# A change to a kernel

A Trainium2 kernel in raw Bass. Each change is traced through the code before it is run; then its result is given, and at the end why.

## The inputs

From the reference program:

~~~python
D_MODEL = 1024
BATCH = 1
SEQ = 256
DEPTH = 1
CTX_LEN = 256
GRID_W = 64
D_MIX = D_MODEL
RW_WIDTH = D_MIX // 2
RW_HEAD = 64
RW_HEADS = RW_WIDTH // RW_HEAD
DECAY_LORA = 64
AAA_LORA = 64
MLA_WIDTH = D_MIX - RW_WIDTH
MLA_HEADS = 8
QK_NOPE = 64
QK_ROPE = 32
QK_DIM = QK_NOPE + QK_ROPE
V_HEAD = MLA_WIDTH // MLA_HEADS
Q_LORA = 384
KV_LORA = 256
AXIS_DIM = QK_ROPE // 2
ROPE_THETA = 10000.0
Q_BLOCK = 128
NORM_EPS = 1e-6
LNX_EPS = 64e-5
ATTN_SCALE = QK_DIM ** -0.5
N_SHIFT = 3 * RW_WIDTH + 2 * DECAY_LORA + 2 * AAA_LORA
MLA_LAT = Q_LORA + KV_LORA + QK_ROPE
D_IN = N_SHIFT + RW_WIDTH + MLA_LAT + MLA_WIDTH
SPLITS = (N_SHIFT, N_SHIFT + RW_WIDTH, N_SHIFT + RW_WIDTH + MLA_LAT)
DEPTH_2 = 2
CHUNK = 64
N_META = 16
N_HEADS = 8
N_KV_HEADS = 2
HEAD_DIM = 128
KV_GROUP = N_HEADS // N_KV_HEADS
ATTN_WIDTH = N_HEADS * HEAD_DIM
IDX_HEADS = 8
IDX_DIM = 64
TOPK_MAX = 256
Q_BLOCK_2 = 64
RNN_WIDTH = D_MODEL
RNN_BLOCKS = 8
RNN_BLOCK_DIM = RNN_WIDTH // RNN_BLOCKS
def setup_inputs(seed=0):
    out = dict(first_inputs(seed))
    for name, value in second_inputs(seed + 1).items():
        if name != "x":
            out[name + "_2"] = value
    return out
def setup_inputs(seed=0):
    import zlib
    import numpy as np
    out = dict(_drawn_inputs(seed))
    spreads = {}
    factors = {'rw_w2': 7.85,
     'rw_a0': 3.393,
     'rw_kk': 3.256,
     'rw_ka': 3.158,
     'rw_lnx_g': 2.97,
     'rw_lnx_b': 4.525,
     'mla_q_norm_g': 8.0,
     'mla_kv_norm_g': 5.397,
     'mix_norm_g_2': 2.793,
     'q_norm_g_2': 8.0,
     'k_norm_g_2': 8.0,
     'rnn_ba_2': 8.0,
     'rnn_bx_2': 8.0,
     'conv_dw_b_2': 4.258,
     'conv_ln_g_2': 6.856,
     'conv_ln_b_2': 6.216,
     'ffn_norm_g_2': 4.344}
    for name, (base, spread) in spreads.items():
        noise = np.random.default_rng([zlib.crc32(name.encode()), seed]).standard_normal(out[name].shape)
        drawn = base * np.exp(spread * noise) if base else spread * noise
        out[name] = jnp.asarray(drawn.astype(out[name].dtype))
    for name, factor in factors.items():
        out[name] = (out[name] * factor).astype(out[name].dtype)
    return out
~~~

## The kernel

This version passes the check below. Parts that the changes do not touch are left out, as marked.

~~~python
from contextlib import ExitStack
import numpy as np
import concourse.bass as bass
from concourse import mybir
F32 = mybir.dt.float32
ALU = mybir.AluOpType
ACT = mybir.ActivationFunctionType
AX_X = mybir.AxisListType.X
P = 128
D = 1024
KD = D // P
TX = 256
T1 = 2 * TX
META = 16
# ... lines 15 to 17 left out
CH = 64
NCH = T1 // CH
# ... lines 20 to 44 left out
def key_tiles(t):
    return [(at, min(n, KEYS[t] - at)) for at, n in KT if at < KEYS[t]]
# ... lines 47 to 57 left out
def place(spec, name):
    at = 0
    for known, n in spec:
        if known == name:
            return at, n
        at += n
    raise KeyError(name)
def over(ap, n):
    return ap.unsqueeze(1).broadcast_to((ap.shape[0], n, ap.shape[1]))
def along(ap, n):
    return ap.unsqueeze(2).broadcast_to((ap.shape[0], ap.shape[1], n))
def build(nc, x_h, const0_h, const1_h, const2_h, param1_h, param2_h, meta_h, w1_h, w2_h, out_h):
    with ExitStack() as ctx:
        def sb(name, shape):
            return ctx.enter_context(nc.sbuf_tensor(name, shape, F32))
        def sem(name):
            return ctx.enter_context(nc.semaphore(name))
        PS = ctx.enter_context(nc.psum_tensor("PS", [P, 8, 512], F32))
        ring = sb("ring", [P, RING, SLOT])
# ... lines 77 to 80 left out
        H = sb("H", [P, KD, T2])
# ... lines 82 to 89 left out
        def cut(base, *shape):
            n = int(np.prod(shape))
            assert base + n <= ARENA, (base, n)
            return shaped(arena[:, base:base + n], *shape)
# ... lines 94 to 97 left out
        def const(buffer, spec, name, *shape):
            at, n = place(spec, name)
            return shaped(buffer[:, at:at + n], *(shape or (n,)))
        ident, ones = const(c0, CONST0, "ident"), const(c0, CONST0, "ones")
        def level_mask(d, l):
            i = 6 * d + l
            return H[:, i // 4, META + CH * (i % 4):META + CH * (i % 4) + CH]
        eye = H[:, 3, META:META + CH]
        blk, perm32 = const(cst, CONST1, "blk"), const(cst, CONST1, "perm32")
        mcos, msin = const(cst, CONST1, "mcos"), const(cst, CONST1, "msin")
        mask, lev = const(cst, CONST1, "mask", 2, 128), const(cst, CONST1, "lev", 6, CH)
# ... lines 109 to 126 left out
        BKF = cut(16640, 2, 4, NCH, 2, CH)
        low = cut(23808, 1024)
        KSS, KSC = cut(16640, 4, T1), cut(18688, 4, T1)
        YF = cut(30976, 2, 4, TX)
        USH = cut(30976, 4, T1)
        DT, GATES = cut(33024, 2, 4, 512), (cut(37120, 4, T1), cut(28928, 4, T1))
        WDIAG = cut(28928, 2, 4, P)
        TA, TB = (cut(33024 + i * 2048, 4, T1) for i in range(2))
        QM, KM, VM = cut(24832, 8, TX), cut(26880, 8, T1), cut(30976, 4, 512)
        PTM, PM, MT1 = cut(37120, 2, 4, TX), cut(10496, 4, 512), cut(10496, 3, 512)
        LSQ, LSK = cut(28928, 3, TX), cut(29696, 2, T1)
        lent = ring[:, :, :].rearrange("p a b -> p (a b)")
        def lend(i, *shape):
# ... lines 140 to 146 stand in the diff
        AR, EX = [cut(at, 2, 4, 2, CH) for at in (14592, 37120, 10496)], cut(7936, 2, 4, CH)
        SC, MOD, G1 = small(0, KD, 2), small(16, 24, 2), small(64, KD, 2)
        C0, KA1, PC = small(80, 14), small(96, 4), small(100, 2, 4, NCH)
        EPSN = small(252, 2)
        FM = small(168, KD)
        MNEG, MSUM, MRS = small(204, 16), small(220, 16), small(236, 16)
        cosa, sina, cosi, sini = (const(cst, CONST2, n) for n in ("cosa", "sina", "cosi", "sini"))
        adm = const(cst, CONST2, "adm", 3, T2)
        q2 = [{n: const(par2[:, l, :], PARAM2, n) for n, _ in PARAM2} for l in range(LAYERS)]
        conv_w = [const(par2[:, l, :], PARAM2, "conv_w", KD, 4) for l in range(LAYERS)]
        dw_w = [const(par2[:, l, :], PARAM2, "dw_w", KD, 31) for l in range(LAYERS)]
        NT = cut(0, KD, T2)
# ... lines 159 to 192 left out
        consts_in, consts1_in, params_in, x_in = (
            sem("consts_in"), sem("consts1_in"), sem("params_in"), sem("x_in"))
        slot_in = [sem(f"slot_in{i}") for i in range(RING)]
        tile_made, tile_kept = sem("tile_made"), sem("tile_kept")
        lora_in = sem("lora_in")
        c_sig, c_silu = sem("c_sig"), sem("c_silu")
        sq_ready, sums_ready, root_ready, mod_made = (
            sem("sq_ready"), sem("sums_ready"), sem("root_ready"), sem("mod_made"))
        h_ready = sem("h_ready")
        lat_sq, lat_sums, lat_root, lat_normed = (
            sem("lat_sq"), sem("lat_sums"), sem("lat_root"), sem("lat_normed"))
        mq_made, mq_kept, mk_made, mk_kept, mv_made, mv_kept = (
            sem("mq_made"), sem("mq_kept"), sem("mk_made"), sem("mk_kept"), sem("mv_made"), sem("mv_kept"))
        swap_made, roped = sem("swap_made"), sem("roped")
        ms_made, ms_max, ms_exp, mp_ready, mpt_made, mpt_kept, mo_made, mo_kept = (
            sem("ms_made"), sem("ms_max"), sem("ms_exp"), sem("mp_ready"), sem("mpt_made"),
            sem("mpt_kept"), sem("mo_made"), sem("mo_kept"))
        shifted, tanh_ready, bias_ready, lora_made, lora_kept = (
            sem("shifted"), sem("tanh_ready"), sem("bias_ready"), sem("lora_made"), sem("lora_kept"))
        dir_ready, gates_scaled = sem("dir_ready"), sem("gates_scaled")
        kk_sq, kk_sums, kk_var, kk_root = sem("kk_sq"), sem("kk_sums"), sem("kk_var"), sem("kk_root")
# ... lines 214 to 223 stand in the diff
        SPENT = 2 * list(SCAN_COUNTS.values())
        pn_in, pn_mean, pn_sq, pn_var, pn_root, rw_ready = (
            sem("pn_in"), sem("pn_mean"), sem("pn_sq"), sem("pn_var"), sem("pn_root"), sem("rw_ready"))
        x1_made, x1_kept = sem("x1_made"), sem("x1_kept")
        fn_sq, fn_sums, fn_root = sem("fn_sq"), sem("fn_sums"), sem("fn_root")
        def weights(n, *shape):
            return shaped(ring[:, n % RING, 0:int(np.prod(shape))], *shape)
        def slot_wait(pe, n):
            pe.wait_ge(slot_in[n % RING], 16 * (n // RING + 1))
        def halves(h):
            return slice(64 * h, 64 * h + 64)
        def by_chunk(ap):
            return ap.rearrange("p c (n t) -> p (c n) t", t=CH)
# ... lines 237 to 241 left out
        for i in range(14):
            WIN_TILES.append((P, T1, USH[:, i % 4, :], ACT.Copy))
        for i in range(4):
            WIN_TILES.append((P, TX, REST[:, i, :], ACT.Silu))
        for i in range(3):
            WIN_TILES.append((P, TX, REST[:, 4 + i, :], ACT.Copy))
        for i in range(2):
            WIN_TILES.append((P, T1, KVL[:, i, :], ACT.Copy))
        WIN_TILES.append((32, T1, KVL[64:96, 2, :], ACT.Copy))
        for i in range(4):
            WIN_TILES.append((P, TX, REST[:, 7 + i, :], ACT.Silu))
        def keep_mla(act, j):
# ... lines 254 to 257 left out
            nc.scalar.activation(PTM[:, h % 2, :, P * t:P * t + P],
                                 PS[:, 6 + j % 2, :].rearrange("p (s q) -> p s q", s=4),
                                 ACT.Copy).then_inc(mpt_kept, 1)
        def mla_product(pe, h):
# ... lines 262 to 264 left out
            else:
                pe.wait_ge(SCAN[h]["exps_made"], 1)
            for s in range(4):
                last = nc.tensor.matmul(PS[halves(h % 2), h % 2, 0:TX], VM[:, s, 64 * h:64 * h + 64],
                                        PTM[:, h % 2, s, :], start=s == 0, stop=s == 3)
            last.then_inc(mo_made, 1)
        def mla_out(dve, h):
            dve.wait_ge(mo_made, h + 1)
            o = REST[halves(h % 2), 7 + h // 2, :]
            nc.vector.tensor_tensor(o, o, PS[halves(h % 2), h % 2, 0:TX], ALU.mult).then_inc(mo_kept, 1)
        KSQ, RSK = cut(30136, 2, T2), cut(30680, 2, T2)
        consts2_in, params2_in, fm_ready, fn_added, mix_in, h_made = (
            sem("consts2_in"), sem("params2_in"), sem("fm_ready"), sem("fn_added"), sem("mix_in"), sem("h_made"))
        out_in = sem("out_in")
# ... lines 279 to 285 left out
        L = dict(zip(LAYER_COUNTS, zeroed))
# ... lines 287 to 298 left out
        def slot_free(sp, n):
            if n < WIN:
                sp.wait_ge(tile_made, n + 1)
            elif n < UQ:
                sp.wait_ge(tile_made, WIN + 2 * (n - WIN) + 2)
            elif n < WO1:
                sp.wait_ge(mv_made, 4)
            elif n < R1:
                sp.wait_ge(x1_made, 2 * (n - WO1) + 2)
            else:
# ... lines 309 to 318 left out
                elif FF_S <= i < DN_S:
                    sp.wait_ge(L["up_made"], B["up_made"] + 2 * ((i - FF_S) // 2) + 2)
                elif i >= DN_S:
# ... lines 322 to 330 left out
        def tensor_layers(pe, l):
# ... lines 332 to 372 left out
            for i in range(8):
# ... lines 374 to 379 left out
                if 2 <= i < 6:
# ... lines 381 to 387 left out
                    for j in range(4):
                        h = 4 * g + j
                        last = mm(PS[:, 4 + j, nk], QIb[halves(h % 2), h // 2, META + P * t:META + P * t + P],
                                  KIb[halves(h % 2), nk], start=True, stop=True)
# ... lines 392 to 399 left out
            for i in range(4):
                if i == 3:
                    pe.wait_ge(L["qk_read"], B["qk_read"] + 3)
                    pe.wait_ge(L["kept"], B["kept"] + V_M + 2)
                    for t, (at, n) in enumerate(KT):
                        for g in range(2):
                            last = nc.tensor.transpose(PS[0:n, 4 + t, P * g:P * g + P], VR[:, g, at:at + n], ident)
# ... lines 407 to 427 left out
            R = rounds(l)
            each = 12 // len(R)
            for r, (t, g) in enumerate(R):
# ... lines 431 to 437 left out
                project(GT_S + each * r, GT_M + 2 * each * r, NQ)
                pe.wait_ge(L["prob"], B["prob"] + r + 1)
                for j in range(4):
                    for s, (at, n) in enumerate(key_tiles(t)):
                        last = nc.tensor.transpose(PS[0:n, 4 + j, P * s:P * s + rows], SB[0:rows, j, at:at + n],
                                                   ident[0:rows, 0:rows])
                last.then_inc(L["pt_made"], 1)
                for i in range(1, each):
                    project(GT_S + each * r + i, GT_M + 2 * (each * r + i), NQ)
# ... lines 447 to 522 left out
        def scalar_layers(act, l):
# ... lines 524 to 552 left out
            for i in range(4):
                keep(QI_M + i, QIb[:, i, NQ], ACT.Copy)
            def swap_halves(out, src, n):
                for lo in range(0, src.shape[0], 2 * n):
                    a(out[lo:lo + n], src[lo + n:lo + 2 * n], ACT.Copy, scale=-1.0)
                    last = a(out[lo + n:lo + 2 * n], src[lo:lo + n], ACT.Copy)
                return last
            act.wait_ge(L["made"], B["made"] + KI_M + 1)
            a(WT, PS[64:72, KI_M % 4, NW], ACT.Copy)
            for h in range(2):
                last = a(KIb[halves(h), :], PS[0:64, KI_M % 4, NW], ACT.Copy)
# ... lines 564 to 567 left out
            for i in range(8):
                if i == 1:
                    act.wait_ge(L["wi_made"], B["wi_made"] + 1)
                    a(WI.rearrange("p t h -> p (t h)"), PS[:, 4, 0:16], ACT.Copy).then_inc(L["wi_kept"], 1)
# ... lines 572 to 577 left out
                for f in range(2):
                    m = CV_M + 2 * i + f
                    c = 2 * (i // 2) + f
                    if i % 2 == 0:
                        keep(m, CVA[:, c, 30:], ACT.Copy, nw=NW)
                    else:
                        keep(m, CVG[:, c, :], ACT.Sigmoid, nw=NW)
            for i in range(8):
                keep(Q_M + i, Qb[:, i, NQ], ACT.Copy)
            for i in range(2):
                keep(K_M + i, Kb[:, i, :], ACT.Copy, nw=NW)
# ... lines 589 to 592 left out
            for i in range(2):
                keep(V_M + i, VR[:, i, :], ACT.Copy, nw=NW)
            for i in range(8):
                if i == 7:
                    for t, (_, rows) in enumerate(KT):
                        act.wait_ge(L["v_turned"], B["v_turned"] + t + 1)
                        a(Vb[0:rows, t, :], PS[0:rows, 4 + t, 0:256], ACT.Copy).then_inc(L["v_kept"], 1)
                keep(XR_M + i, XR[:, i, 3:], ACT.Copy, nw=NW)
# ... lines 601 to 628 left out
            R = rounds(l)
            each = 2 * (12 // len(R))
            for r, (t, g) in enumerate(R):
# ... lines 632 to 640 left out
                for i in range(2):
                    keep(GT_M + each * r + i, GT[:, each * r + i, NQ], ACT.Sigmoid)
                act.wait_ge(L["pt_made"], B["pt_made"] + r + 1)
                for j in range(4):
                    h = 4 * g + j
                    whole = sum(n == P for _, n in key_tiles(t))
                    if whole:
                        last = a(PT[:, 0:whole, h, first:first + rows],
                                 PS[:, 4 + j, 0:P * whole].rearrange("p (s q) -> p s q", q=P), ACT.Copy)
                    for s, (_, n) in enumerate(key_tiles(t)):
                        if n < P:
                            last = a(PT[0:n, s, h, first:first + rows], PS[0:n, 4 + j, P * s:P * s + rows], ACT.Copy)
# ... lines 653 to 660 left out
                for i in range(2, each):
                    keep(GT_M + each * r + i, GT[:, each * r + i, NQ], ACT.Sigmoid)
            for h in range(8):
                act.wait_ge(L["o_made"], B["o_made"] + h + 1)
                a(AT[:, h, NQ], PS[:, 4 + h % 4, NQ], ACT.Copy).then_inc(L["o_kept"], 1)
# ... lines 666 to 694 left out
        def vector_layers(dve, l):
# ... lines 696 to 769 left out
            tt(RL[:, :, NQ], RL[:, :, NQ], over(SINR[:, NQ], 4), ALU.mult)
            tt(QIb[:, :, NQ], QIb[:, :, NQ], over(COSR[:, NQ], 4), ALU.mult)
# ... lines 772 to 817 left out
            for b in range(3):
# ... lines 819 to 822 left out
                tt(TQ[:, 0:n, nw], TQ[:, 0:n, nw], over(sina[:, nw], n), ALU.mult)
                tt(to, to, over(cosa[:, nw], n), ALU.mult)
# ... lines 825 to 851 left out
            R = rounds(l)
            conv_until = (68, 80, 86, 90, 92, 94, 106, 124) if len(R) == 6 else (68, 80, 88, 92, 98, 124)
            conv_work(*conv_until[0:2])
            for r, (t, g) in enumerate(R):
# ... lines 856 to 862 left out
                stt(s, PS[0:rows, 4:8, 0:nk], ATT_SCALE, over(bias, 4), ALU.mult, ALU.add)
                dr()
                v.tensor_reduce(NM[0:rows], s, axis=AX_X, op=ALU.max, negate=True).then_inc(L["max"], 1)
                at, to = conv_until[r + 1:r + 3]
                conv_work(at, min(at + 2, to))
# ... lines 868 to 871 left out
                conv_work(min(at + 2, to), to)
                if len(R) == 6:
                    if r == 1:
                        rnn_inputs()
                    elif r in (2, 3):
                        rnn_scan(4 * (r - 2), 4 * (r - 1))
                elif r == 0:
                    rnn_inputs()
                elif r in (1, 2):
# ... lines 881 to 883 left out
        def vector_branches(dve, l):
# ... lines 885 to 889 left out
            for i in range(32):
                b, f = divmod(i, 8)
                if i == 4:
                    dve.wait_ge(L["conv_sum"], B["conv_sum"] + 1)
                    stt(CVG[:, :, NQ], over(PS[:, 4, NQ], 8), -1.0 / D, CVG[:, :, NQ], ALU.mult, ALU.add
# ... lines 895 to 898 left out
                if i == 9:
                    dve.wait_ge(L["conv_root"], B["conv_root"] + 1)
                    tt(CVG[:, :, NQ], CVG[:, :, NQ], over(TQ[:, 0, NQ], 8), ALU.mult).then_inc(L["conv_normed"], 1)
# ... lines 902 to 905 left out
                elif b < 3:
# ... lines 907 to 935 left out
        def heads(c):
            return slice(CH * c, CH * c + CH)
        def scan_values(pe):
            for n in range(NCH):
                for c in range(4):
                    for h in range(2):
                        last = nc.tensor.matmul(PS[halves(1 - h), 4 + n // 2, 256 * (n % 2) + CH * c:256 * (n % 2) + CH * c + CH],
                                                SH[halves(h), 8 + c, CH * n:CH * n + CH], ident[halves(h), halves(h)],
# ... lines 944 to 946 left out
        def chunk_sums(pe, n, banks):
            for q in range(4):
                for d in range(2):
                    c = chunk_at(d, n)
                    t = halves(c % 2)
                    last = nc.tensor.matmul(PS[:, banks[d], P * q:P * q + P], DT[t, d, c // 2, P * q:P * q + P], mask[t, d, :],
                                            start=True, stop=True)
                    if q == 3:
                        last.then_inc(SCAN[d]["sums_made"], 1)
        def chunk_exps(act, n, d, bank):
            S = SCAN[d]
            act.wait_ge(S["sums_made"], n + 1)
            sums = PS[:, bank, :].rearrange("p (c s t) -> p c s t", c=4, s=2)
            nc.scalar.activation(PC[:, d, :, chunk_at(d, n)], sums[:, :, 1, CH - 1 if d == 0 else 0], ACT.Exp, scale=-DECAY)
            nc.scalar.activation(AR[n % 3][:, d].rearrange("p c s t -> p (c s t)"), PS[:, bank, :], ACT.Exp, scale=-DECAY)
            nc.scalar.activation(EX[:, d], sums[:, :, 1, :], ACT.Exp, scale=DECAY).then_inc(S["exps_made"], 1)
        def prepare(dve, n, d):
            v, S, c = nc.vector, SCAN[d], chunk_at(d, n)
            dve.wait_ge(S["exps_made"], n + 1)
            ar = AR[n % 3][:, d]
            v.scalar_tensor_tensor(ar[:, :, 0, :], ar[:, :, 0, :], -1.0,
                                   KK[:, c // 4:8:2, CH * (c % 4):CH * (c % 4) + CH], ALU.mult, ALU.mult)
            v.tensor_tensor(ar[:, :, 1, :], ar[:, :, 1, :], SH[:, 0:4, heads(c)], ALU.mult).then_inc(S["prepared"], 1)
        GROWN = (1, 0)
        def columns(w, l, s):
            return w.rearrange("p (a s b) -> p a s b", s=2, b=1 << l)[:, :, s, :]
# ... lines 973 to 980 stand in the diff
                pe.wait_ge(S["bk_ready"], n + 1)
                if n == 1:
                    pe.wait_ge(S["exps_made"], 2)
                elif n:
                    pe.wait_ge(S["u_kept"], n - 1)
                for q, h in each:
                    a, b, o = AR[n % 3][halves(h), d, q, 0, :], BKF[halves(h), d, q, c, h, :], halves(h)
                    mm(PS[o, 4 * d + 2, heads(q)], a, b, start=True, stop=True)
                    last = mm(PS[o, 4 * d + 2, heads(4 + q)], b, a, start=True, stop=True)
                last.then_inc(S["a_made"], 1)
            def key_products(n):
                w = P if n >= 4 else CH
                for S in SCAN:
                    pe.wait_ge(S["prepared"], n + 1)
                    pe.wait_ge(S["bk_ready"], n + 1)
                    if n >= 2:
                        pe.wait_ge(S["s_kept"], n - 1)
                for q, h in each:
                    for d in range(2):
                        c, o = chunk_at(d, n), halves(h)
                        last = mm(PS[halves(1 - h), 4 * d + 3, w * q:w * q + w], BKF[o, d, q, c, 1 - h, :],
                                  AR[n % 3][o, d, q, :, :].rearrange("p s t -> p (s t)")[:, 0:w], start=True, stop=True)
                        if (q, h) == (3, 1):
                            last.then_inc(SCAN[d]["b_made"], 1)
            def turn(n, d):
                S, c = SCAN[d], chunk_at(d, n)
                if n < NCH - 1:
                    pe.wait_ge(S["a_kept"], n + 2)
                    pe.wait_ge(S["first_masked"], n + 2)
                else:
                    pe.wait_ge(S["u_kept"], n)
                for q in range(4):
# ... lines 1013 to 1067 stand in the diff
                    pe.wait_ge(S["b_kept"], min(m + 2, NCH))
                    if m:
                        pe.wait_ge(S["s_kept"], m)
                last = mm(PS[halves(h), 4 * d + 3, heads(q)], MKA[o, m % 2, d, q, :], VT[o, chunk_at(d, m), q, :],
                          start=q == 0, stop=m == 0 and q == 3)
                if (q, h) == (3, 1):
                    last.then_inc(S["v_made"], 1)
            def state_part(m, d, q, h):
                S = SCAN[d]
                if (q, h) == (0, 0):
                    pe.wait_ge(S["v_made"], m + 1)
                last = mm(PS[halves(h), 4 * d + 3, heads(q)], AR[m % 3][halves(h), d, q, 0, :],
                          ST[halves(h), m % 2, d, q, :], start=False, stop=q == 3)
                if (q, h) == (3, 1):
                    last.then_inc(S["rh_made"], 1)
# ... lines 1083 to 1089 stand in the diff
                          AR[n % 3][halves(h), d, q, 1, :], start=True, stop=True)
                if (q, h) == (3, 1):
                    last.then_inc(S["r_made"], 1)
            def right_sides(n):
                m = n - 1
                for q, h in each:
                    if m >= 0:
                        value(m, 0, q, h)
                    if 4 <= n < NCH:
                        output_product(n, 1, q, h)
                for q, h in each:
                    if m >= 0:
# ... lines 1102 to 1104 left out
                for q, h in each:
# ... lines 1106 to 1109 left out
            def solve(m, d):
                S, par = SCAN[d], m % 2
                pe.wait_ge(S["t_kept"], m + 1)
                pe.wait_ge(S["exps_made"], min(m + 3, NCH))
                pe.wait_ge(S["zf_ready"], m + 1)
                pe.wait_ge(S["rh_kept"], m + 1)
                for q, h in each:
                    last = mm(PS[halves(h), 4 * d + 2, heads(q)], ZW[halves(h), par, d, 0, q, :], RH[halves(h), d, q, :],
# ... lines 1118 to 1120 left out
                    if m < NCH - 1:
                        o = halves(1 - h)
                        last = mm(PS[halves(h), 4 * d + 3, heads(4 + q)], BKN[o, par, d, q, heads(h)],
                                  VT[o, chunk_at(d, m), q, :], start=q == 0, stop=False)
                        if (q, h) == (3, 1):
                            last.then_inc(S["sv_made"], 1)
            def state_step(m, d):
                S = SCAN[d]
                pe.wait_ge(S["sv_made"], m + 1)
                pe.wait_ge(S["u_kept"], m + 1)
                for q, h in each:
                    last = mm(PS[halves(h), 4 * d + 3, heads(4 + q)], BKN[halves(h), m % 2, d, q, heads(h)],
                              US[halves(h), d, q, :], start=False, stop=q == 3)
                last.then_inc(S["s_made"], 1)
# ... lines 1135 to 1141 stand in the diff
                if (q, h) == (3, 1):
                    last.then_inc(S["yv_made"], 1)
            def output(m, d, q, h):
                S, par, o = SCAN[d], m % 2, halves(h)
                if (q, h) == (0, 0):
                    pe.wait_ge(S["yv_made"], m - 3)
                    pe.wait_ge(S["u_kept"], m + 1)
                out = PS[o, 4 * d + 1, heads(4 + q)]
                mm(out, ST[o, par, d, q, :], AR[m % 3][o, d, q, 1, :], start=False, stop=False)
                last = mm(out, US[o, d, q, :], MRB[o, par, d, q, :], start=False, stop=q == 3)
                if (q, h) == (3, 1):
                    last.then_inc(S["y_made"], 1)
            def outputs(m):
                for q, h in each:
                    output_value(m, 0, q, h)
                for q, h in each:
                    output_value(m, 1, q, h)
                    output(m, 0, q, h)
            for d in range(2):
                first_products(0, d)
            key_products(0)
# ... lines 1163 to 1170 stand in the diff
                                pe.wait_ge(SCAN[d]["t_kept"], n)
                        chunk_sums(pe, n + 1, (2, 6))
                    if l == 2 and m >= 0:
                        solve(m, 0)
                    if l == 3 and 0 <= m < NCH - 1:
                        for d in range(2):
                            state_step(m, d)
                    if l == 4 and n < NCH - 1:
                        key_products(n + 1)
# ... lines 1180 to 1186 stand in the diff
                        solve(m, 1)
                    if l in (3, 4) and n < NCH - 1:
                        first_products(n + 1, l - 3)
                    if l == 5 and n < NCH:
                        turn(n, 1)
                    if l == 5 and m >= 4:
                        outputs(m)
                        for q, h in each:
                            output(m, 1, q, h)
        def scalar_scan(act):
            a = nc.scalar.activation
            def q4(bank):
                return bank.rearrange("p (q x) -> p q x", q=4)
            def keep_first(n, d):
                S = SCAN[d]
                act.wait_ge(S["a_made"], n + 1)
                if n:
                    act.wait_ge(S["xl_ready"], 5 * n)
                a(AS[:, d], q4(PS[:, 4 * d + 2, 0:256]), ACT.Copy).then_inc(S["a_kept"], 1)
# ... lines 1206 to 1213 stand in the diff
                a(RH[:, d], q4(PS[:, 4 * d + 3, 0:256]), ACT.Copy).then_inc(S["rh_kept"], 1)
            def keep_solved(m, d):
                S = SCAN[d]
                act.wait_ge(S["u_made"], m + 1)
                a(US[:, d], q4(PS[:, 4 * d + 2, 0:256]), ACT.Copy).then_inc(S["u_kept"], 1)
            def keep_turned(n, d):
                S = SCAN[d]
                act.wait_ge(S["t_made"], n + 1)
                if n >= 2:
                    act.wait_ge(S["s_made"], n - 1)
                a(BKN[:, n % 2, d], q4(PS[:, 4 * d + 2, :]), ACT.Copy).then_inc(S["t_kept"], 1)
            for d in range(2):
                keep_first(0, d)
            for n in range(NCH + 1):
                m = n - 1
                for l in range(1, 6):
# ... lines 1230 to 1250 left out
                    if l == 5 and m >= 4:
                        for d in range(2):
                            S, c = SCAN[d], chunk_at(d, m)
                            act.wait_ge(S["y_made"], m - 3)
                            a(YF[:, d, :, heads(c - 4)], q4(PS[:, 4 * d + 1, 256:512]), ACT.Copy).then_inc(S["y_kept"], 1)
        def pool_scan(pool):
            tt = nc.gpsimd.tensor_tensor
            def scale_keys(n, d):
                S, c = SCAN[d], chunk_at(d, n)
                pool.wait_ge(S["exps_made"], n + 1)
                bk = BKF[:, d, :, c, :, :]
                tt(bk, bk, EX[:, d].unsqueeze(2).broadcast_to((P, 4, 2, CH)), ALU.mult).then_inc(S["bk_ready"], 1)
            for d in range(2):
                scale_keys(0, d)
            for n in range(NCH):
                m = n - 1
                for l in range(1, 6):
                    for d in range(2):
                        S = SCAN[d]
                        if l == 1:
                            pool.wait_ge(S["a_kept"], n + 1)
                        if n:
                            pool.wait_ge(S["p_made"], 5 * (n - 1) + l)
                        tt(XL[:, l - 1, d], AS[:, d], over(level_mask(d, l), 4), ALU.mult).then_inc(S["xl_ready"], 1)
                    if l == 2 and 1 <= m < NCH - 1:
                        for d in range(2):
                            S, c = SCAN[d], chunk_at(d, m)
                            pool.wait_ge(S["s_kept"], m)
                            tt(SP[:, d], ST[:, m % 2, d], along(PC[:, d, :, c], CH), ALU.mult).then_inc(S["sp_ready"], 1)
                if n < NCH - 1:
                    for d in range(2):
                        scale_keys(n + 1, d)
        def vector_scan(dve):
            v = nc.vector
            tt, dr = v.tensor_tensor, v.drain
            def q4(bank):
# ... lines 1287 to 1309 stand in the diff
                if n >= 2:
                    dve.wait_ge(S["v_made"], n - 1)
                last = tt(MKA[:, n % 2, d], part(PS[:, 4 * d + 3, :], n, 0), over(mask[:, d, 0:CH], 4), ALU.mult)
                if n >= 4:
                    if n >= 6:
                        dve.wait_ge(S["y_made"], n - 5)
                    last = tt(MRK[:, n % 2, d], part(PS[:, 4 * d + 3, :], n, 1), over(mask[:, d, CH:P], 4), ALU.mult)
                last.then_inc(S["b_kept"], 1)
            def grown(n, l, d):
                S = SCAN[d]
                dve.wait_ge(S["dz_made"], 5 * n + l)
# ... lines 1321 to 1332 stand in the diff
                tt(MRB[:, n % 2, d], q4(PS[:, 4 * d + 1, 256:512]), over(mask[:, d, CH:P], 4), ALU.mult
                   ).then_inc(S["r_kept"], 1)
            def state(m, d):
                S, c = SCAN[d], chunk_at(d, m)
                dve.wait_ge(S["s_made"], m + 1)
                if 1 <= m:
                    dve.wait_ge(S["sp_ready"], m)
                for q in range(4):
                    made, end, to = PS[:, 4 * d + 3, heads(4 + q)], PC[:, d, q, c:c + 1], ST[:, (m + 1) % 2, d, q, :]
                    if m:
                        last = v.scalar_tensor_tensor(to, made, end, SP[:, d, q, :], ALU.mult, ALU.add)
                    else:
# ... lines 1345 to 1391 stand in the diff
        def _(sp):
            sp.dma_start(par[:, 0:total(PARAM1)], param1_h).then_inc(params_in, 16)
            sp.dma_start(c0[:, :], const0_h).then_inc(consts_in, 16)
            for n in range(R1):
                if n >= RING:
                    slot_free(sp, n - RING)
                if n == WO1:
                    sp.wait_ge(steps_over, 4)
                sp.dma_start(ring[:, n % RING, :], w1_h[STREAM[n]]).then_inc(slot_in[n % RING], 16)
                if n == WIN + 1:
                    sp.dma_start(low, w1_h[LORA, :, 0:1024]).then_inc(lora_in, 16)
# ... lines 1403 to 1413 left out
        def _(pe):
            mm = nc.tensor.matmul
            pe.wait_ge(consts_in, 16)
            def decay_products(d):
                for t in range(4):
                    mm(PS[:, 4 + t, :], SH[halves(d), 12, P * t:P * t + P], low[halves(d), 0:512],
# ... lines 1420 to 1423 left out
            def gate_products(d):
                for c in range(4):
                    last = mm(PS[:, 4 + c, :], low[halves(d), 512 + P * c:512 + P * c + P],
                              SH[halves(d), 13, :], start=True, stop=True)
# ... lines 1428 to 1534 left out
            for i in range(19):
                if i < 16:
# ... lines 1537 to 1539 left out
                    elif i >= 2:
# ... lines 1541 to 1592 left out
        def _(act):
# ... lines 1594 to 1602 left out
            for n in range(12):
                act.wait_ge(tile_made, n + 1)
                a(ROWS[0:2, 256 * n:256 * n + 256], PS[0:2, n % 4, 0:256], ACT.Copy).then_inc(tile_kept, 1)
# ... lines 1606 to 1661 left out
            for h in range(8):
                act.wait_ge(mq_made, h + 1)
                a(QM[0:96, h, :], PS[0:96, h % 4, 0:TX], ACT.Copy).then_inc(mq_kept, 1)
            for h in range(8):
                act.wait_ge(mk_made, h + 1)
                a(KM[0:64, h, :], PS[0:64, h % 4, :], ACT.Copy).then_inc(mk_kept, 1)
            for t in range(4):
                act.wait_ge(mv_made, t + 1)
                a(VM[:, t, :], PS[:, t, :], ACT.Copy).then_inc(mv_kept, 1)
            for i in range(NCH // 2):
                act.wait_ge(vt_made, i + 1)
                a(VT[:, 2 * i:2 * i + 2].rearrange("p n c i -> p (n c i)"), PS[:, 4 + i, :], ACT.Copy).then_inc(vt_kept, 1)
# ... lines 1674 to 1687 left out
            inverse_root(TA[:, :, 0:TX], PS[:, 4:8, 0:TX], CH, 1, pn_root)
# ... lines 1689 to 1698 left out
        def _(pool):
            g = nc.gpsimd
            pool.wait_ge(consts1_in, 16)
            for d in range(2):
                for l in range(6):
                    g.tensor_tensor(level_mask(d, l), lev[:, l, :], mask[:, 1 - d, 0:CH], ALU.mult)
            pool.wait_ge(consts_in, 16)
            g.tensor_tensor(eye, ident[:, 0:CH], ident[:, CH:P], ALU.add)
            g.drain()
            pool.wait_ge(dir_ready, 1)
            for d in range(2):
                pool.wait_ge(lora_kept, 3 + d)
                for h in range(2):
                    o = halves(h)
                    g.tensor_tensor(slots_of(BKF[o, d], h).rearrange("p (b n) t -> p b n t", n=4),
                                    KK[o].rearrange("p b (n t) -> p b n t", t=CH),
                                    two(GATES[d])[o].rearrange("p b (n t) -> p b n t", t=CH), ALU.mult)
# ... lines 1716 to 1718 left out
            for h in range(2):
                o = halves(h)
                g.tensor_tensor(KDS[o].rearrange("p c (n t) -> p c n t", t=CH), BKF[o, 0, :, 4:8, 1 - h, :],
# ... lines 1722 to 1730 left out
        def _(dve):
# ... lines 1732 to 1747 left out
            tt(SQ1, XT, over(rs, KD), ALU.mult)
# ... lines 1749 to 1787 left out
            for d in range(2):
                dve.wait_ge(gates_scaled, d + 1)
                for h in range(2):
                    o = halves(h)
# ... lines 1792 to 1807 left out
            v.tensor_copy(KM[r, :, :], over(KVL[r, 2, :], 8))
            dve.wait_ge(swap_made, 2)
            for i in range(4):
                q, part = QM[r, 2 * i:2 * i + 2, :], MT1[r, i % 2, :].rearrange("p (h t) -> p h t", h=2)
                tt(part, PS[r, 4 + i, :].rearrange("p (h t) -> p h t", h=2), over(msin[r], 2), ALU.mult)
                tt(q, q, over(mcos[r], 2), ALU.mult)
# ... lines 1814 to 1844 left out
            stt(y, PS[:, 4:8, 0:TX], -1.0 / CH, y, ALU.mult, ALU.add)
# ... lines 1846 to 1868 left out
def layout_constants():
# ... lines 1870 to 1878 left out
    t = {"ident": np.eye(P), "ones": np.ones((P, P))}
# ... lines 1880 to 1892 left out
    t["restart"] = np.tile(np.arange(T1) % CH != 0, (P, 1))
# ... lines 1894 to 1905 left out
def columns(a):
    a = np.asarray(a)
    return a.reshape(-1, P).T
# ... lines 1909 to 1914 left out
def layout_first(v):
    par = {"norm_g": columns(v["norm_g"]), "ada_b": columns(v["ada_b"]),
           "c": np.stack([v["c"][0].reshape(KD, P), v["c_ctx"].reshape(KD, P)], 1).reshape(16, P).T,
           "mu": columns(v["shift_mu"]), "w0": columns(v["rw_w0"]), "a0": columns(v["rw_a0"]),
           "kk": columns(v["rw_kk"]), "ka": columns(v["rw_ka"]), "rk": columns(v["rw_rk"]),
           "lnx_g": columns(v["rw_lnx_g"]), "lnx_b": columns(v["rw_lnx_b"]), "q_g": columns(v["mla_q_norm_g"]),
           "kv_g": columns(v["mla_kv_norm_g"]), "final_g": columns(v["final_g"])}
# ... lines 1922 to 1930 left out
def layout_layer(v, l):
    g = lambda n: v[n + "_2"][l]
    par = {"mix_g": columns(g("mix_norm_g")), "q_g": columns(g("q_norm_g")), "k_g": columns(g("k_norm_g")),
           "conv_w": g("rnn_conv_w").reshape(4, KD, P).transpose(2, 1, 0).reshape(P, 32),
           "conv_b": columns(g("rnn_conv_b")), "ba": columns(g("rnn_ba")), "bx": columns(g("rnn_bx")),
           "lam": columns(g("rnn_lambda")),
           "dw_w": g("conv_dw_w").reshape(31, KD, P).transpose(2, 1, 0).reshape(P, 248),
           "dw_b": columns(g("conv_dw_b")), "ln_g": columns(g("conv_ln_g")), "ln_b": columns(g("conv_ln_b")),
           "ffn_g": columns(g("ffn_norm_g"))}
    w = g("w_in")
    at = np.cumsum([0, 1024, 256, 256, 512, 64, 8, 1024, 1024, 2048, 3072])
    q, k, vv, qi, ki, wi, xr, yg, cv, gt = (w[:, a:b] for a, b in zip(at[:-1], at[1:]))
# ... lines 1943 to 1975 left out
~~~

## The check

Each version is built for the chip and then run in the instruction-level simulator with its race detector on. The run must end, and the outputs must be finite and agree with the reference within bounds. A version can fail by a data race, a semaphore race, a deadlock, NaN or inf, wrong values, a read of memory that it has not written, or a refusal by the build. The simulator fills memory that was never written with NaN and refuses most reads of bytes that still belong to an earlier tile.

## Change 1, to the kernel above

~~~diff
--- before.py
+++ after.py
@@ -140,7 +140,7 @@
             return shaped(lent[:, 512 * i:512 * i + int(np.prod(shape))], *shape)
         VT, XL = lend(0, NCH, 4, CH), lend(4, 5, 2, 4, CH)
         ZW, AS = lend(9, 2, 2, 2, 4, CH), lend(13, 2, 4, CH)
-        P1 = [lend(14, 2, 4, CH)] + [cut(at, 2, 4, CH) for at in (11520, 12032, 38144, 38656)]
+        P1 = lend(14, 2, 2 * CH)
         RH, BKN = lend(15, 2, 4, CH), cut(24832, 2, 2, 4, 128)
         MKA, MRB, MRK = cut(26880, 2, 2, 4, CH), cut(27904, 2, 2, 4, CH), cut(28928, 2, 2, 4, CH)
         ST, US, SP = cut(29952, 2, 2, 4, CH), cut(6912, 2, 4, CH), cut(7424, 2, 4, CH)
@@ -214,10 +214,10 @@
         pool_keys = sem("pool_keys")
         keys_ready, bon_in, bon_sums = sem("keys_ready"), sem("bon_in"), sem("bon_sums")
         steps_over, vt_made, vt_kept = sem("steps_over"), sem("vt_made"), sem("vt_kept")
-        zeroed = [sem(f"zeroed{i}") for i in range(68)]
+        zeroed = [sem(f"zeroed{i}") for i in range(66)]
         SCAN_COUNTS = dict(
             a_made=NCH, a_kept=NCH, first_masked=NCH, first_ready=NCH, b_made=NCH, b_kept=NCH, t_made=NCH, t_kept=NCH, xl_ready=5 * NCH, z_ready=4 * NCH,
-            p_made=5 * NCH, p_kept=5 * NCH, dz_made=5 * NCH, dw_made=4 * NCH, w_ready=4 * NCH, bk_ready=NCH, v_made=NCH, rh_made=NCH - 1, rh_kept=NCH, yv_made=NCH // 2,
+            p_made=5 * NCH, p_kept=5 * NCH, dz_made=5 * NCH, w_ready=5 * NCH, bk_ready=NCH, v_made=NCH, rh_made=NCH - 1, rh_kept=NCH, yv_made=NCH // 2,
             u_made=NCH, u_kept=NCH, sv_made=NCH - 1, s_made=NCH - 1, s_kept=NCH - 1, sp_ready=NCH - 2, y_made=NCH // 2,
             y_kept=NCH // 2, r_made=NCH // 2, r_kept=NCH // 2, zf_ready=NCH, sums_made=NCH, exps_made=NCH, prepared=NCH)
         SCAN = [dict(zip(SCAN_COUNTS, zeroed[d * len(SCAN_COUNTS):])) for d in range(2)]
@@ -973,8 +973,6 @@
         def tensor_scan(pe):
             mm = nc.tensor.matmul
             each = [(q, h) for q in range(4) for h in range(2)]
-            def home(d, h):
-                return halves(h if d == 0 else 1 - h)
             def first_products(n, d):
                 S, c = SCAN[d], chunk_at(d, n)
                 pe.wait_ge(S["prepared"], n + 1)
@@ -1013,55 +1011,27 @@
                     last = nc.tensor.transpose(PS[:, 4 * d + 2, P * q:P * q + P],
                                                BKF[:, d, q, c, :, :].rearrange("p s t -> p (s t)"), ident)
                 last.then_inc(S["t_made"], 1)
-            def level(n, l, d, q, h):
+            def level(n, l, d):
                 S = SCAN[d]
-                if (q, h) == (0, 0):
-                    pe.wait_ge(S["xl_ready"], 5 * n + l)
-                    if l > 1:
-                        pe.wait_ge(S["z_ready"], 4 * n + l - 1)
-                    else:
-                        pe.wait_ge(S["first_ready"], n + 1)
-                        if n:
-                            pe.wait_ge(S["zf_ready"], n)
-                last = mm(PS[home(d, h), 4 * d, 32 * q:32 * q + 32], XL[halves(h), l - 1, d, q, :],
-                          columns(ZW[halves(h), n % 2, d, 0, q, :], l, GROWN[d]), start=True, stop=True)
-                if (q, h) == (3, 1):
-                    last.then_inc(S["p_made"], 1)
-            def grow(n, l, d, q, h):
-                S, o = SCAN[d], home(d, h)
-                if (q, h) == (0, 0):
-                    pe.wait_ge(S["p_kept"], 5 * n + l)
-                    pe.wait_ge(S["w_ready"], 4 * n + l - 1)
-                last = mm(PS[halves(h), 4 * d, 256 + 32 * q:288 + 32 * q], ZW[o, n % 2, d, 1, q, :],
-                          columns(P1[l - 1][o, d, q, :], l, GROWN[d]), start=True, stop=True)
-                if (q, h) == (3, 1):
-                    last.then_inc(S["dz_made"], 1)
-            def grow_turned(n, l, d):
+                pe.wait_ge(S["xl_ready"], 5 * n + l)
+                if l > 1:
+                    pe.wait_ge(S["z_ready"], 4 * n + l - 1)
+                else:
+                    pe.wait_ge(S["first_ready"], n + 1)
+                    if n:
+                        pe.wait_ge(S["zf_ready"], n)
+                for q, h in each:
+                    last = mm(PS[halves(h), 4 * d, 32 * q:32 * q + 32], XL[halves(h), l - 1, d, q, :],
+                              columns(ZW[halves(h), n % 2, d, 0, q, :], l, GROWN[d]), start=True, stop=True)
+                last.then_inc(S["p_made"], 1)
+            def grow(n, l, d):
                 S = SCAN[d]
-                if l == 1 and n >= 6:
-                    pe.wait_ge(S["y_kept"], n - 5)
-                if l == 2 - d and n >= 4:
-                    pe.wait_ge(S["r_kept"], n - 3)
+                pe.wait_ge(S["p_kept"], 5 * n + l)
+                pe.wait_ge(S["w_ready"], 5 * n + l)
                 for q, h in each:
-                    o = home(d, h)
-                    last = mm(PS[o, 4 * d + 1, 32 * q:32 * q + 32], P1[l - 1][o, d, q, :],
-                              columns(ZW[o, n % 2, d, 1, q, :], l, 1 - GROWN[d]), start=True, stop=True)
-                last.then_inc(S["dw_made"], 1)
-            def front(n, l):
-                behind = (n, l - 1) if l > 1 else (n - 1, 5)
-                for q, h in each:
-                    if n < NCH:
-                        level(n, l, 0, q, h)
-                    if behind[0] >= 0:
-                        grow(*behind, 1, q, h)
-                if behind[1] < 5:
-                    grow_turned(*behind, 1)
-            def back(n, l):
-                for q, h in each:
-                    level(n, l, 1, q, h)
-                    grow(n, l, 0, q, h)
-                if l < 5:
-                    grow_turned(n, l, 0)
+                    last = mm(PS[halves(h), 4 * d, 256 + 32 * q:288 + 32 * q], ZW[halves(h), n % 2, d, 1, q, :],
+                              P1[halves(h), d, 32 * q:32 * q + 32], start=True, stop=True)
+                last.then_inc(S["dz_made"], 1)
             def value(m, d, q, h):
                 o, S = halves(1 - h), SCAN[d]
                 if (q, h) == (0, 0):
@@ -1083,7 +1053,6 @@
             def output_product(n, d, q, h):
                 S, c = SCAN[d], chunk_at(d, n)
                 if (q, h) == (0, 0):
-                    pe.wait_ge(S["w_ready"], 4 * n + 1 - d)
                     if n >= 6:
                         pe.wait_ge(S["y_kept"], n - 5)
                 last = mm(PS[halves(h), 4 * d + 1, heads(4 + q)], BKF[halves(h), d, q, c, h, :],
@@ -1135,7 +1104,6 @@
             def output_value(m, d, q, h):
                 S, o = SCAN[d], halves(1 - h)
                 if (q, h) == (0, 0):
-                    pe.wait_ge(S["w_ready"], 4 * min(m + 2, NCH))
                     pe.wait_ge(S["r_kept"], min(m - 2, NCH // 2))
                 last = mm(PS[halves(h), 4 * d + 1, heads(4 + q)], VT[o, chunk_at(d, m), q, :], MRK[o, m % 2, d, q, :],
                           start=q == 0, stop=False)
@@ -1163,8 +1131,9 @@
             for n in range(NCH + 1):
                 m = n - 1
                 for l in range(1, 6):
-                    if n < NCH or l == 1:
-                        front(n, l)
+                    if n < NCH:
+                        for d in range(2):
+                            level(n, l, d)
                     if l == 1 and n < NCH - 1:
                         if n:
                             for d in range(2):
@@ -1180,7 +1149,8 @@
                     if l == 5 and n < NCH:
                         turn(n, 0)
                     if n < NCH:
-                        back(n, l)
+                        for d in range(2):
+                            grow(n, l, d)
                     if l == 1:
                         right_sides(n)
                     if l == 2 and m >= 0:
@@ -1206,8 +1176,7 @@
             def keep_product(n, l, d):
                 S = SCAN[d]
                 act.wait_ge(S["p_made"], 5 * n + l)
-                p = columns(P1[l - 1][:, d].rearrange("p q t -> p (q t)"), l, GROWN[d])
-                a(p, PS[:, 4 * d, 0:128].rearrange("p (a b) -> p a b", b=1 << l), ACT.Copy).then_inc(S["p_kept"], 1)
+                a(P1[:, d], PS[:, 4 * d, 0:128], ACT.Copy).then_inc(S["p_kept"], 1)
             def keep_right_side(m, d):
                 S = SCAN[d]
                 act.wait_ge(S["rh_made"] if m else S["v_made"], m if m else 1)
@@ -1287,23 +1256,22 @@
                 return bank.rearrange("p (q x) -> p q x", q=4)
             def part(bank, n, s):
                 return q4(bank[:, 0:512 if n >= 4 else 256])[:, :, CH * s:CH * s + CH]
-            def first_masks(n, d):
+            def turned(n, d, k):
+                S = SCAN[d]
+                dve.wait_ge(S["z_ready"] if k else S["first_ready"], 4 * n + k if k else n + 1)
+                z, w = (ZW[:, n % 2, d, i].rearrange("p q t -> p (q t)") for i in range(2))
+                v.transpose(w, z).then_inc(S["w_ready"], 1)
+            def first_mask(n, d):
                 S = SCAN[d]
                 dve.wait_ge(S["a_kept"], n + 1)
                 if n >= 2:
                     dve.wait_ge(S["u_made"], n - 1)
-                tt(ZW[:, n % 2, d, 0], q4(PS[:, 4 * d + 2, 256:512]), over(level_mask(1 - d, 0), 4), ALU.mult)
-                if d == 0:
-                    last = tt(ZW[:, n % 2, d, 1], q4(PS[:, 4 * d + 2, 0:256]), over(level_mask(d, 0), 4), ALU.mult)
-                else:
-                    for h in range(2):
-                        o = halves(h)
-                        last = tt(ZW[halves(1 - h), n % 2, d, 1], q4(PS[o, 4 * d + 2, 0:256]),
-                                  over(level_mask(d, 0)[o], 4), ALU.mult)
-                last.then_inc(S["first_masked"], 1)
+                tt(ZW[:, n % 2, d, 0], q4(PS[:, 4 * d + 2, 256:512]), over(level_mask(1 - d, 0), 4), ALU.mult
+                   ).then_inc(S["first_masked"], 1)
             def first_inverse(n, d):
-                zw = ZW[:, n % 2, d].rearrange("p k q t -> p (k q) t")
-                tt(zw, zw, over(eye, 8), ALU.add).then_inc(SCAN[d]["first_ready"], 1)
+                S, z = SCAN[d], ZW[:, n % 2, d, 0]
+                dve.wait_ge(S["first_masked"], n + 1)
+                tt(z, z, over(eye, 4), ALU.add).then_inc(S["first_ready"], 1)
             def key_products(n, d):
                 S = SCAN[d]
                 dve.wait_ge(S["b_made"], n + 1)
@@ -1321,12 +1289,6 @@
                 z = columns(ZW[:, n % 2, d, 0].rearrange("p q t -> p (q t)"), l, GROWN[d])
                 dz = PS[:, 4 * d, 256:384].rearrange("p (a b) -> p a b", b=1 << l)
                 tt(z, z, dz, ALU.add).then_inc(S["z_ready"] if l < 5 else S["zf_ready"], 1)
-            def grown_turned(n, l, d):
-                S = SCAN[d]
-                dve.wait_ge(S["dw_made"], 4 * n + l)
-                w = columns(ZW[:, n % 2, d, 1].rearrange("p q t -> p (q t)"), l, 1 - GROWN[d])
-                dw = PS[:, 4 * d + 1, 0:128].rearrange("p (a b) -> p a b", b=1 << l)
-                tt(w, w, dw, ALU.add).then_inc(S["w_ready"], 1)
             def output_part(n, d):
                 S = SCAN[d]
                 dve.wait_ge(S["r_made"], n - 3)
@@ -1345,47 +1307,38 @@
                         last = v.tensor_scalar(to, made, end, None, ALU.mult)
                 last.then_inc(S["s_kept"], 1)
             for d in range(2):
-                for l in range(1, 5):
-                    v.memset(columns(P1[l - 1][:, d].rearrange("p q t -> p (q t)"), l, 1 - GROWN[d]), 0.0)
-            for d in range(2):
-                first_masks(0, d)
-            dr()
+                first_mask(0, d)
             for d in range(2):
                 first_inverse(0, d)
+            for d in range(2):
+                turned(0, d, 0)
             for d in range(2):
                 key_products(0, d)
             for n in range(NCH + 1):
                 m = n - 1
                 for l in range(1, 6):
-                    if l > 1 and n < NCH:
-                        grown(n, l - 1, 1)
-                        grown_turned(n, l - 1, 1)
-                    elif l == 1 and n:
-                        grown(n - 1, 5, 1)
                     if l == 3 and 0 <= m < NCH - 1:
                         for d in range(2):
                             state(m, d)
                     if l == 5 and n < NCH - 1:
-                        first_masks(n + 1, 1)
                         key_products(n + 1, 0)
                     if n < NCH:
-                        grown(n, l, 0)
+                        for d in range(2):
+                            grown(n, l, d)
                         if l < 5:
-                            grown_turned(n, l, 0)
+                            for d in range(2):
+                                turned(n, d, l)
                     if l == 1 and 4 <= n < NCH:
-                        for d in range(2):
+                        for d in (1, 0):
                             output_part(n, d)
                     if l == 2 and n < NCH - 1:
                         for d in range(2):
                             prepare(dve, n + 1, d)
-                    if l == 3 and n < NCH - 1:
-                        first_masks(n + 1, 0)
-                    if l == 4 and n < NCH - 1:
-                        dr()
-                        first_inverse(n + 1, 0)
+                    if l in (3, 4) and n < NCH - 1:
+                        first_mask(n + 1, l - 3)
+                        first_inverse(n + 1, l - 3)
+                        turned(n + 1, l - 3, 0)
                     if l == 5 and n < NCH - 1:
-                        dr()
-                        first_inverse(n + 1, 1)
                         key_products(n + 1, 1)
         block = ctx.enter_context(nc.Block())
         @block.sync
~~~

### Trace

1. The hunks in order.
 - `P1` shrinks from five buffers to one, `lend(14, 2, 2 * CH)`.
 - `zeroed` goes from 68 to 66; `dw_made` goes, and `w_ready` becomes `5 * NCH`.
 - `home` goes. `level` and `grow` (bank 4d columns 0:128 and 256:384) and the PE loop are rewritten, and `grow_turned`, `front` and `back` go.
 - `output_product` and `output_value` lose a `w_ready` wait (bank 4d+1).
 - `keep_product` writes the compact `P1[:, d]`.
 - On VectorE, `turned` transposes `ZW[..., 0]` into `ZW[..., 1]`. `first_mask` keeps only the z half. `grown_turned` and the memset go, and the loop order changes.

2. Semaphore table. Keys a_made to z_ready are 10, p_made to yv_made are 9, u_made to sp_ready are 6, y_made is 1, and y_kept to prepared are 7. That is 33 per direction, so 66. `turned` runs for k = 0..4 on each n, so its total is 5*NCH = 40, as declared. `LAYER_COUNTS` is left out, so whether its zip still fits 66 is not visible.

3. `P1` space and shape. `lend(14, 2, 128)` takes 256 words from 7168, below the next lend at 7680. `PS[:, 4 * d, 0:128]` and `P1[:, d]` are both [128, 128]. `grow` reads `P1[halves(h), d, 32 * q:32 * q + 32]`, the same order in which `level` wrote 32 columns per q. All columns read are written by the copy, so the removed memset leaves nothing unwritten.

4. Does a 32x32 transpose give the needed W? The Trainium skill's VectorE page says its transpose works on independent 32x32 blocks. A [128, 256] operand therefore transposes each block in place. After the mask and eye, z has 2x2 diagonal blocks; after level k its blocks have size 2^(k+1). The last transpose, k = 4, sees 32x32 diagonal blocks and zeros off them, so it is the true transpose. Level 5 makes 64-blocks, but `if l < 5` skips a transpose there. `grow` then forms W.T @ P1 = Z @ P1, with both operands on `halves(h)`. The values are right if the ordering holds.

5. Can the single `P1` be overwritten while `grow` reads it? `keep_product(n, l, d)` waits `p_made` 5n+l. `level(n, l, d)` waits `z_ready` 4n+l-1, raised by `grown` after `dz_made` of level l-1; for l = 1 it waits `zf_ready` n. The earlier reader has finished, so this closes.

6. Bank 4d. `grow` waits `p_kept`, so ScalarE has left the bank. The next `level` waits `z_ready` or `zf_ready`, so VectorE has left it too. Bank 4d+1 no longer holds dw, so the removed `w_ready` waits guarded a reader that is gone. `y_kept` and `r_kept` still guard the columns that remain.

7. `first_mask` and deadlock. At VectorE trip (n, 3), `first_mask(n+1, 0)` waits `a_kept` n+2. PE reaches `first_products(n+1, 0)` at its l = 3, after `grow(n, 3, 1)`, which needs `w_ready` 5n+3, given at VectorE l = 2. Its other waits are `prepared` n+2 from VectorE l = 2, and for n = 0 `exps_made` 2, otherwise `u_kept` n from the solve at l = 2. The printed lines show no cycle. `key_products(n+1, 0)` at VectorE l = 5 needs PE l = 4, whose `s_kept` n comes from `state` at l = 3. The ScalarE order in the left-out lines cannot be checked.

8. Same-engine order on VectorE. `first_inverse` waits `first_masked` n+1, and `turned` waits `first_ready` n+1 or `z_ready` 4n+k, so each read after write there has a wait. ZW parity reuse is held by `u_made` n for z, and by the `dz_made` already seen for w.

9. Which transpose does each `w_ready` value stand for? `grow` waits `pe.wait_ge(S["w_ready"], 5 * n + l)`, meant as k = l-1 of chunk n. Direction 0, n = 0, in VectorE order:
 - before the loop, turned(0,0,0): 1
 - l = 1, turned(0,0,1): 2
 - l = 2, turned(0,0,2): 3
 - l = 3, turned(0,0,3): 4
 - l = 3, later in the same trip, `if l in (3, 4)` gives `turned(n + 1, l - 3, 0)`, which is turned(1,0,0): 5
 - l = 4, turned(0,0,4): 6.
 
 `grow(0, 5, 0)` waits for 5. That value is raised by the next chunk's transpose into `ZW[:, 1, 0, 1]`, not by turned(0,0,4), which writes the `ZW[:, 0, 0, 1]` that this matmul reads as stationary operand.

10. Direction 1: turned(1,1,0) runs at l = 4, after turned(0,1,4), so 5 is the right transpose. A middle trip for direction 0, n = 3: 15 + 4 = 19 after k = 3, then 20 from turned(4,0,0), then 21 from turned(3,0,4); `grow(3, 5, 0)` waits 20. The last trip, n = 7, makes no next chunk, so 40 is k = 4 and correct. The early count touches l = 5, direction 0, n = 0..6.

11. Does something else order turned(n,0,4) before `grow(n, 5, 0)`? PE waits before that `grow`:
 - `level(n, 5, 0)` and `level(n, 5, 1)` on `z_ready` 4n+4 of each direction. The VectorE loop issues grown(n,4,0), grown(n,4,1), then turned(n,0,4). Both increments come before the transpose.
 - `turn(n, 0)` on `a_kept` n+2 and `first_masked` n+2 of direction 0, from l = 3.
 - `key_products(n+1)` on `prepared` and `s_kept`, both from l = 3 or earlier, and on `bk_ready` from GpSimd.
 - `xl_ready` from GpSimd, whose waits are `a_kept`, `p_made`, `s_kept` and `exps_made`.
 - `p_kept` from ScalarE after `p_made` 5n+5; its printed waits name no later VectorE increment.
 
 The first wait past the transpose is `first_masked` n+2 of direction 1, inside `turn(n, 1)`, which PE issues after `grow`. The transpose and the matmul's read are therefore unordered.

12. Is it a semaphore race instead? All `w_ready` increments of one direction come from VectorE in queue order, so value 5 always has the same producer. It is simply the wrong one. What stays unordered is the SBUF access to `ZW[:, n % 2, 0, 1]`.

13. Weighing. The layout, the 32x32 transpose and the shared `P1` hold on the printed lines. The direction 0 count runs one early at level 5 in seven of eight chunks, leaving PE's read and VectorE's write without an order. Wrong values would need the matmul to win the timing, whereas the detector sees the missing order on any schedule. The forecast is a data race, first met at n = 0, level 5, direction 0.

Verdict before the run: it fails with a data race (chance of passing: 5 in 100).

### Result

The version failed with a data race.

~~~text
RaceCondition: Single-core race (core 0)
READ(ring) without proper synchronization with prior op WRITE(ring) which is DVE instruction #214, but this READ is only synchronized with DVE instructions through #213.
Prior Instruction I-10571 : DVE StreamTranspose wait:S[zeroed9]>=4 out=[dt.float32@ring_set+4864:[[8192, 128], [1, 256]]] in=[dt.float32@ring_set+4608:[[8192, 128], [1, 256]]]  update:S[zeroed13]++1
Current Instruction I-1594 :  PE Matmult wait:S[zeroed13]>=5 out=[dt.float32@PS_set+256:[[4096, 64], [1, 32]]] in=[dt.float32@ring_set+7168:[[8192, 64], [1, 32]], dt.float32@ring_set+4864:[[8192, 64], [1, 64]]] start_tensor_calc=True stop_tensor_calc=True tile_size=(64, 64) tile_position=(0, 0) 
~~~

## Trying a fix

Step 9 found this fault. `zeroed13` is direction 0's `w_ready`; the read of `ring` at +4864 is `grow(0, 5, 0)`, and DVE #214 is `turned(0, 0, 4)`. Transposes must increment in chunk order, so the next chunk's first transpose belongs after it.

~~~diff
--- before.py
+++ after.py
@@ -1338,5 +1338,7 @@
                         first_mask(n + 1, l - 3)
                         first_inverse(n + 1, l - 3)
-                        turned(n + 1, l - 3, 0)
+                        if l == 4:
+                            for d in range(2):
+                                turned(n + 1, d, 0)
                     if l == 5 and n < NCH - 1:
                         key_products(n + 1, 1)
~~~

At VectorE l = 4, `turned(n, d, 4)` now raises 5n+5 before `turned(n + 1, d, 0)` raises 5n+6, so each wait names its own transpose. Totals stay 40. The delayed transpose is first needed by `grow(n + 1, 1, 0)`, so no wait cycle appears. Bank 4d+1 stays ordered through `zf_ready` and `y_kept` on the printed lines. The remaining risk is a later fault hidden by the stop at n = 0, or ScalarE's left-out order. Chance of passing: 85 in 100.

The patched version passed the check.

The run confirms that the new order passes the whole check, with no second fault; it was not run on a chip. The patch cures the fault: all five transposes of a chunk now count before the next chunk's first. It gives up issuing direction 0's next transpose at l = 3. The threshold was another place: `grow(n, 5, 0)` could wait 5n+6 for n = 0 to 6. "Transposes must increment in chunk order" holds only while that threshold stays. The try's sentence on bank 4d+1 is too broad: on the printed lines nothing waits for `y_kept` 3 before `output_value(7, d)` writes the columns that ScalarE reads after `outputs(6)`. That order has to come through a later ScalarE increment, such as the `rh_kept` 8 that `solve(7, d)` waits for, and its place in ScalarE's loop is in the left-out lines.

## Why change 1 failed

The deciding rule, from the code's counts, is that a threshold covers only the increments issued up to it. Before change 1, `w_ready` counted only four `grown_turned` steps per chunk, all issued before the next chunk's; the first matrices came under `first_ready`, so `4 * n + l - 1` was exact. The Trainium skill's architecture page says engines synchronize only through semaphores, so a chip could read a stale or half-written W (not run).

The trace in hindsight. Step 9 decided it, with the count 1 to 6 for direction 0; the counts of steps 2 and 10 hold when recounted. One sentence of step 11 is false: the first PE wait past the transpose is not `first_masked` n+2 of direction 1 in `turn(n, 1)`. It is `w_ready` 5n+5 of direction 1 in `grow(n, 5, 1)`, raised by `turned(n, 1, 4)`, which VectorE issues after `turned(n, 0, 4)`. PE issues it after `grow(n, 5, 0)`, so the conclusion stands.

Step 7's list of the other waits of `first_products(n + 1, 0)` leaves out `bk_ready` n+2 from GpSimd; the printed lines show no cycle through it. Step 6 credits `y_kept` and `r_kept` too broadly: `output_product(5, d)` waits on neither. Its order after `output_part(4, d)` comes from `zf_ready` 5, waited on by `level(5, 1, d)` and raised by VectorE after that part.

Steps 2 and 7 left `LAYER_COUNTS` and the ScalarE order open. The patched version, which keeps the 66 semaphores, was built and ran to the end, so neither stops it in the simulator. It also keeps the 32x32 transpose and the single `P1` of steps 4 and 5, which settles their values and ordering in the simulator only.

To carry over. When one semaphore counts steps of several chunks, list its increments in the producer's issue order, including those for the next chunk issued early, and check which instruction raises each awaited value.
